# A change to a kernel

A Trainium2 kernel in Tile. Each change is traced through the code before it is run; then its result is given, and at the end why.

## The inputs

From the reference program:

~~~python
D_MODEL = 1024
BATCH = 1
SEQ = 256
DEPTH = 2
GRID_W = 64
CTX_LEN = 256
N_ADA = 9
D_FF = 2816
NORM_EPS = 1e-6
RET_HEADS = 8
RET_QK_DIM = 64
RET_V_DIM = 128
RET_CHUNK = 128
RET_ROPE_BASE = 10000.0
ATT_HEADS = 8
ATT_KV_HEADS = 2
ATT_HEAD_DIM = 64
ATT_GROUP = ATT_HEADS // ATT_KV_HEADS
WINDOW = 128
ATT_BLOCK = 128
ROPE_BASE = 10000.0
RWKV_HEADS = 8
RWKV_HEAD_DIM = 64
DECAY_LORA = 64
AAA_LORA = 64
MV_LORA = 32
GATE_LORA = 128
RWKV_GN_EPS = 64e-5
RWKV_DECAY_SCALE = 0.6065306597126334
RET_QK_W = RET_HEADS * RET_QK_DIM
RET_V_W = RET_HEADS * RET_V_DIM
ATT_Q_W = ATT_HEADS * ATT_HEAD_DIM
ATT_KV_W = ATT_KV_HEADS * ATT_HEAD_DIM
RWKV_W = RWKV_HEADS * RWKV_HEAD_DIM
RWKV_SPLITS = (RWKV_W, RWKV_W, RWKV_W, DECAY_LORA, DECAY_LORA, AAA_LORA, AAA_LORA, GATE_LORA)
RWKV_IN = sum(RWKV_SPLITS)
N_BRANCH = 3
IN_SPLITS = (RET_QK_W, RET_QK_W, RET_V_W, RET_V_W, ATT_Q_W, ATT_KV_W, ATT_KV_W, RWKV_IN, N_BRANCH * D_MODEL)
N_IN = sum(IN_SPLITS)
~~~

The reference program's inputs, by name, type and shape:

~~~text
x: float32 [1, 256, 1024]
c: float32 [1, 1024]
ctx: float32 [1, 256, 1024]
c_ctx: float32 [1024]
ada_w: float32 [2, 1024, 9216]
ada_b: float32 [2, 9216]
norm_w: float32 [2, 3, 1024]
ffn1_w_in: float32 [2, 1024, 5632]
ffn1_w_out: float32 [2, 2816, 1024]
ffn2_w_in: float32 [2, 1024, 5632]
ffn2_w_out: float32 [2, 2816, 1024]
mix_w_in: float32 [2, 1024, 8832]
ret_decay_logit: float32 [2, 2, 8]
att_q_norm: float32 [2, 64]
att_k_norm: float32 [2, 64]
att_sink: float32 [2, 8]
rwkv_shift: float32 [2, 3, 1920]
rwkv_w0: float32 [2, 2, 512]
rwkv_w_up: float32 [2, 2, 64, 512]
rwkv_a0: float32 [2, 2, 512]
rwkv_a_up: float32 [2, 2, 64, 512]
rwkv_g_up: float32 [2, 128, 512]
rwkv_k_k: float32 [2, 512]
rwkv_k_a: float32 [2, 512]
rwkv_r_k: float32 [2, 8, 64]
rwkv_v0: float32 [1, 512]
rwkv_v_down: float32 [1, 1024, 32]
rwkv_v_up: float32 [1, 32, 512]
rwkv_gn_w: float32 [2, 512]
rwkv_gn_b: float32 [2, 512]
w_branch_ret: float32 [2, 1024, 1024]
w_branch_att: float32 [2, 512, 1024]
w_branch_rwkv: float32 [2, 512, 1024]
w_out: float32 [2, 1024, 1024]
~~~

## The kernel

This version passes the check below. Parts that the changes do not touch are left out, as marked.

~~~python
import numpy as np
from contextlib import ExitStack
import concourse.bass as bass
import concourse.tile as tile
from concourse import mybir
F32 = mybir.dt.float32
F32R = mybir.dt.float32r
BF16 = mybir.dt.bfloat16
I32 = mybir.dt.int32
AF = mybir.ActivationFunctionType
ALU = mybir.AluOpType
AX = mybir.AxisListType
PSUM = bass.MemoryType.PSUM
DRAM = bass.MemoryType.DRAM
D = 1024
KT = 8
FT = 22
# ... lines 18 to 23 stand in the diff
def grp(src, n0):
    return [(src, kt, n0 + j) for kt in range(KT) for j in range(2)]
def plan_ffn(wi, wo):
    out = []
    for hf in range(2):
        for p in range(hf * HF, hf * HF + HF):
            out.append((f"g{p}", fm(wi, p)))
            out.append((f"u{p}", fm(wi, FT + p)))
# ... lines 32 to 58 stand in the diff
    for n in range(KT):
# ... lines 60 to 66 stand in the diff
    def take(s, key):
        k, b = s.plan[s.at]
        assert k == key, (k, key)
        s.at += 1
        r = list(range(s.pos, s.pos + len(b)))
# ... lines 72 to 91 stand in the diff
    pp = es.enter_context(tc.tile_pool(name="pp", bufs=1, space=PSUM))
    dp = es.enter_context(tc.tile_pool(name="dp", bufs=1, space=DRAM))
# ... lines 94 to 102 stand in the diff
        if dbg is not None and name in dbg:
            SP.dma_start(out=O[name], in_=ap)
    def const(name):
        t = mk(list(I[name].shape), "c_" + name)
        SP.dma_start(out=t, in_=I[name])
        return t
    CS = (slice(0, 256), slice(256, 512))
    def span(S):
        return slice(S[0] * 256, S[-1] * 256 + 256)
    ident = const("ident")
# ... lines 113 to 117 left out
        PE.matmul(o, w[0], h[0], start=start, stop=False)
        PE.matmul(o, w[0], h[1], start=False, stop=False)
        PE.matmul(o, w[1], h[0], start=False, stop=stop)
    def rsqrt(y, x):
        p, n = x.shape
        p0 = RS0[0]
        a = mk([128, 64], "rs_i", 2, I32)[p0:p0 + p, :n]
        b = mk([128, 64], "rs_t", 2)[p0:p0 + p, :n]
        V.tensor_scalar(a, x.bitcast(I32), 1, None, ALU.logical_shift_right)
        V.tensor_scalar(y.bitcast(I32), a, -1.0, float(0x5f3759df), ALU.mult, ALU.add)
        for _ in range(3):
            V.tensor_tensor(b, y, y, ALU.mult)
            V.scalar_tensor_tensor(b, b, -0.5, x, ALU.mult, ALU.mult)
            V.scalar_tensor_tensor(y, b, 1.5, y, ALU.add, ALU.mult)
    RS0 = [0]
    st = {}
    def split(dst, src, scale=None):
        if scale is None:
            A.copy(dst[0], src)
            V.tensor_sub(dst[1], src, dst[0].bitcast(F32))
        else:
            A.activation(dst[0], src, AF.Copy, scale=scale)
            V.scalar_tensor_tensor(dst[1], src, scale, dst[0].bitcast(F32), ALU.mult, ALU.subtract)
# ... lines 141 to 153 left out
        raw = mk([128, 1024], "m", 4)
        SP.dma_start(out=raw, in_=I["ada"][l, m * 8 + kt])
# ... lines 156 to 173 left out
    def norm(l, j, base, S, fine=None):
        tt = [q for s in S for q in (2 * s, 2 * s + 1)]
        ssq = st["ssq"]
        p1 = ps("mm")
# ... lines 178 to 184 left out
        bc = ps("mm")
        for q in tt:
            PE.matmul(bc[:, q * 128:q * 128 + 128], rs[:, q:q + 1].to_broadcast([128, 128]), ident, start=True, stop=True)
        sc = mk([128, 8, 2], "nA", 2)
# ... lines 189 to 191 left out
        H = []
# ... lines 193 to 206 left out
    def hl(h, c):
        return h[:, 0, c], h[:, 1, c]
    def dense(W, key, H, c, o):
        bl = W.take(key)
        for j, t in enumerate(bl):
            mm3(o[:, c], W.get(t), hl(H[j], c), j == 0, j == len(bl) - 1)
# ... lines 213 to 219 stand in the diff
        tasks = list(tasks)
        per = -(-len(tasks) // 20)
        for hf in range(2):
            hid = []
            for j in range(HF):
                p = hf * HF + j
                pg, pu = ps("mm"), ps("mm")
                dense(W, f"g{p}", H, c, pg)
                dense(W, f"u{p}", H, c, pu)
# ... lines 229 to 235 stand in the diff
                    t()
                tasks = tasks[per:]
            if hf == 0:
                V.tensor_scalar(gate, mods[l, base + 2], 0.5, None, ALU.mult)
            for n in range(KT):
                po = ps("mm")
# ... lines 242 to 253 left out
    def layer_consts(l, st):
        vec = mk([128, 85], "vec", 1)
        SP.dma_start(out=vec, in_=I["vec"][l])
        st["vec"] = vec
        rv = mk([128, 152], "rowv", 1)
        SP.dma_start(out=rv, in_=I["rowv"][l].partition_broadcast(128))
# ... lines 260 to 264 left out
        A.activation(u, u, AF.Exp, scale=-1.0)
# ... lines 266 to 274 left out
        lg = mk([128, 16], "lg", 1)
        V.scalar_tensor_tensor(lg, q, -2.0, u, ALU.mult, ALU.add)
        lg256 = mk([128, 16], "lg256", 1)
# ... lines 278 to 287 stand in the diff
        for g in range(4):
            SP.dma_start(out=rot[g * 32:g * 32 + 32, c], in_=q[(g ^ 1) * 32:(g ^ 1) * 32 + 32, c])
        V.tensor_tensor(q[:, c], q[:, c], st["cos"][:, c], ALU.mult)
        V.tensor_tensor(rot[:, c], rot[:, c], st["sin"][:, c], ALU.mult)
        V.tensor_tensor(q[:, c], q[:, c], rot[:, c], ALU.add)
        return q
    def ret_decay(h, st):
# ... lines 295 to 311 stand in the diff
        dense(W, f"rq{p}", H, c, o)
        q = rope_fm(o, c, st)
        o = ps("mm")
        dense(W, f"rk{p}", H, full, o)
# ... lines 316 to 318 left out
        for half in range(2):
            o = ps("mm")
# ... lines 321 to 324 left out
            ov = o.rearrange("p (a d) -> p a d", d=128)
            mu = mk([128, 4], "mu", 2)
            V.tensor_reduce(mu, ov, axis=AX.X, op=ALU.add)
            V.tensor_scalar(mu, mu, -1.0 / 1024, None, ALU.mult)
# ... lines 329 to 375 stand in the diff
        c = span(S)
        for n in range(KT):
            o = ps("mm")
            dense(W, f"bra{n}", outs[:4], c, o)
            if n % 2 == 0:
                M.append(mk([128, 2, 512], "m", 4))
            A.copy(m_view(M, n, c), o[:, c])
    def gate(W, key, H, c):
        o = ps("mm")
# ... lines 385 to 388 left out
    def ret_branch_b(W, H, outs, S, M, n):
        c = span(S)
        g = gate(W, f"gr{n}", H, c)
        o = ps("mm")
        dense(W, f"brb{n}", outs[4:], c, o)
        m = m_view(M, n, c)
        V.tensor_tensor(m, m, o[:, c], ALU.add)
        V.scalar_tensor_tensor(m, g[:, c], 1.0, m, ALU.add, ALU.mult)
    def branch(W, gk, bk, H, outs, S, M, n):
        c = span(S)
        g = gate(W, gk, H, c)
        o = ps("mm")
        dense(W, bk, outs, c, o)
        V.scalar_tensor_tensor(g[:, c], g[:, c], 1.0, o[:, c], ALU.add, ALU.mult)
# ... lines 403 to 409 stand in the diff
        rv = st["rowv"]
        V.tensor_scalar(rv[:, 24:88], rv[:, 24:88], 0.125, None, ALU.mult)
        st["sink"], st["wq"], st["wk"] = rv[:, 16:24], rv[:, 24:88], rv[:, 88:152]
        st["tab"] = []
        for j, w in enumerate((st["wq"], st["wk"])):
            tb = ph[:, 384 + j * 256:640 + j * 256].rearrange("p (x t f) -> p x t f", x=4, t=2)
            w1 = w[:, 0:32].unsqueeze(1).to_broadcast([128, 2, 32])
            w2 = w[:, 32:64].unsqueeze(1).to_broadcast([128, 2, 32])
            V.tensor_tensor(tb[:, 0], tr[:, 0], w1, ALU.mult)
            V.tensor_tensor(tb[:, 1], tr[:, 1], w2, ALU.mult)
            V.tensor_tensor(tb[:, 2], tr[:, 1], w1, ALU.mult)
            V.tensor_tensor(tb[:, 3], tr[:, 0], w2, ALU.mult)
            st["tab"].append(tb)
    def att_tok(W, H, bl, half):
        o = ps("mm")
# ... lines 425 to 429 left out
    def qk_norm(o, nh, half, j, st):
        nc_ = nh * 64
        src = o.rearrange("p (t x) -> p t x", t=2)[:, :, 0:nc_]
# ... lines 433 to 435 left out
        ss = mk([128, 2, 4], "ass", 2)
        rr = mk([128, 2, 4], "arr", 2)
# ... lines 438 to 467 left out
    def att_kv(W, H, st):
        bl = W.take("akv")
        kt_ = ps("mm")
        vt = ft()
        for half in range(2):
            o = att_tok(W, H, bl, half)
            z = qk_norm(o, 2, half, 1, st)
            for t in range(2):
                q = half * 2 + t
                PE.transpose(kt_[:, q * 128:q * 128 + 128], z[:, t * 256:t * 256 + 128], ident)
                A.copy(vt[:, q * 128:q * 128 + 128], o[:, t * 256 + 128:t * 256 + 256])
        kT = ft()
        A.copy(kT, kt_)
        st["kT"], st["v"] = kT, vt
    def att_q(W, H, grp_, S, st, outs):
        bl = W.take(f"aq{grp_}")
        c = span(S)
        qT = [ft(), ft()]
        for half in S:
            o = att_tok(W, H, bl, half)
            z = qk_norm(o, 4, half, 0, st)
            pt = ps("mm")
            for pr in range(2):
                for t in range(2):
                    PE.transpose(pt[:, pr * 256 + t * 128:pr * 256 + t * 128 + 128], z[:, t * 256 + pr * 128:t * 256 + pr * 128 + 128], ident)
            for pr in range(2):
                A.copy(qT[pr][:, CS[half]], pt[:, pr * 256:pr * 256 + 256])
        for pr in range(2):
            att_pair(2 * grp_ + pr, qT[pr], S, st, outs)
    def att_pair(pj, q, S, st, outs):
        c = span(S)
        kT, v = st["kT"], st["v"]
        po = ps("mm")
        for qt in range(c.start // 128, 4):
            qs = slice(qt * 128, qt * 128 + 128)
            n = 256 if qt < 2 else 512
            for hh in range(2):
                hb = slice(64 * hh, 64 * hh + 64)
                sk = st["sink"][:, pj * 2 + hh:pj * 2 + hh + 1]
                sc = ps("mm")
# ... lines 508 to 511 left out
                sm = mk([128, 4], "asm", 4)
# ... lines 513 to 520 left out
                pt = ps("mm")
# ... lines 522 to 528 left out
        ro = mk([128, 2, 512], "ro", 4, F32R)
# ... lines 530 to 539 left out
        V.scalar_tensor_tensor(d[:, :, 0:255], s[:, :, 1:256], w[:, 2:3], d[:, :, 0:255], ALU.mult, ALU.add)
    def rw_consts():
# ... lines 542 to 548 stand in the diff
            ub.append([mk([128, 128], f"ub{d}{b}") for b in range(2)])
            for t in ub[-1]:
# ... lines 551 to 557 stand in the diff
        hb = mk([128, 4, 8], "hvec", 1)
        V.tensor_scalar(hb[:, 0], vec[:, 45:53], 0.5, None, ALU.mult)
        V.tensor_scalar(hb[:, 1], vec[:, 53:61], 0.5, None, ALU.mult)
        V.tensor_scalar(hb[:, 2, 0:4], vec[:, 65:69], 0.5, None, ALU.mult)
# ... lines 562 to 564 left out
        lo = []
        for j, (k, c) in enumerate((("wd", full), ("ad", full), ("gd", span(S)))):
            o = ps("mm")
# ... lines 568 to 576 left out
        if l > 0:
            bl = W.take("vd")
            o = ps("mm")
# ... lines 580 to 583 left out
            vd = mk([32, 512], "vd", 1)
            A.copy(vd, o[0:32])
            st["vd"] = vd
    def rw_cols(W, H, l, p, S, st, vf):
        c = span(S)
        full = slice(0, 512)
        R = {}
        vec = st["vec"]
        lw = mk([128, 3, 128], "lora", 1)
        SP.dma_start(out=lw, in_=I["lora"][l, p])
        st["wup"], st["aup"], st["gup"] = lw[:, 0], lw[:, 1], lw[:, 2]
# ... lines 595 to 601 stand in the diff
        if l == 0:
            SP.dma_start(out=vf[p], in_=v)
        else:
            o = ps("rp")
# ... lines 606 to 617 left out
        A.activation(kk, k, AF.Copy, scale=kks)
        A.activation(sq, k, AF.Square, scale=kks)
        o = ps("rp")
        for t in range(4):
            PE.matmul(o[:, 2 * t:2 * t + 2], sq[:, t * 128:t * 128 + 128], st["bones"][:, 0:128:64], start=True, stop=True)
        ss, n = mk([128, 8], "kss", 1), mk([128, 8], "kn", 1)
# ... lines 624 to 626 left out
        nb = ps("rp")
        for t in range(4):
            for h in range(2):
                PE.matmul(nb[64 * h:64 * h + 64, t * 128:t * 128 + 128], n[:, 2 * t + h:2 * t + h + 1].to_broadcast([128, 64]), ident, start=True, stop=True)
        V.tensor_tensor(kk, kk, nb, ALU.mult)
# ... lines 632 to 638 stand in the diff
        rt = lambda: mk([128, 2, 256], "rt", 8)
        ts, ta = rt(), rt()
        for d in range(2):
            rows = slice(64 * d, 64 * d + 64)
            o = ps("rp")
            PE.matmul(o[:, 0:256], st["wup"][rows], st["tw"][rows, c], start=True, stop=True)
            PE.matmul(o[:, 256:512], st["aup"][rows], st["ad"][rows, c], start=True, stop=True)
            A.activation(ts[:, d], o[:, 0:256], AF.Tanh, scale=0.5, bias=hb[:, 0, 4 * d + p:4 * d + p + 1])
# ... lines 647 to 662 stand in the diff
            Pd = ch(P[:, d])
            if want_y:
                V.tensor_tensor(ar[:, d, :, 1], ch(r[:, c]), Pd, ALU.mult)
# ... lines 666 to 672 left out
        A.activation(kd, ta, AF.Identity, scale=hb[:, 2, p:p + 1], bias=hb[:, 2, 4 + p:5 + p])
# ... lines 674 to 678 left out
        X["pc"], X["ar"] = pc, ar
        if want_y:
            t = rt()
# ... lines 682 to 692 stand in the diff
        for q in range(4):
            PE.matmul(o[0:64, q * 128:q * 128 + 128], v[:, c.start + q * 64:c.start + q * 64 + 64], st["cm"], start=True, stop=True)
        ov = o.rearrange("p (c d) -> p c d", c=4)
        A.copy(ve[0:64, 0], ov[0:64])
        A.copy(ve[0:64, 1], ov[0:64])
        for h in range(2):
# ... lines 699 to 777 stand in the diff
        for j in range(4):
            for d in range(2):
                q = j if d == 0 else 3 - j
                U = R["U"][d]
                x = ps("rx")
# ... lines 783 to 785 left out
                rr = mk([64, 128], "rr", 2)
                A.activation(rr, x[0:64, 0:128], AF.Copy, scale=-1.0)
                for h in range(2):
                    hs = slice(64 * h, 64 * h + 64)
                    PE.matmul(x[64:128, 128 + 64 * h:192 + 64 * h], tg[0:64, d, h, q], rr[:, hs], start=True, stop=True)
                V.tensor_copy(ve[64:128, d, q], x[64:128, 128:256])
                if want_u or j < 3:
# ... lines 793 to 798 left out
                    for h in range(2):
                        hs = slice(64 * h, 64 * h + 64)
# ... lines 801 to 806 left out
                if want_y:
                    for h in range(2):
                        hs = slice(q * 128 + 64 * h, q * 128 + 64 * h + 64)
# ... lines 810 to 819 left out
    def rw_out(l, p, s, st, ya, X, out):
        c = CS[s]
        vec = st["vec"]
        y = ya[64:128].rearrange("p c (h d) -> p (c h) d", d=64)
        sqt = mk([128, 512], "rt", 8)
        sq = sqt[64:128].rearrange("p (u d) -> p u d", d=64)
        A.activation(sq, y, AF.Square)
        sst, rrt = mk([128, 8], "yss", 1), mk([128, 8], "yrr", 1)
        ss, rr = sst[64:128], rrt[64:128]
        V.tensor_reduce(ss, sq, axis=AX.X, op=ALU.add)
        V.tensor_scalar(ss, ss, 1.0 / 64, 64e-5, ALU.mult, ALU.add)
        RS0[0] = 64
        rsqrt(rr, ss)
        RS0[0] = 0
        V.tensor_tensor(sq, y, rr.unsqueeze(2).to_broadcast([64, 8, 64]), ALU.mult)
        o = ps("rp")
        for q in range(4):
            PE.transpose(o[:, q * 64:q * 64 + 64], sqt[64:128, q * 128:q * 128 + 128], ident[64:128, 64:128])
        PE.matmul(o[:, 256:512], st["gup"], st["sg"][:, c], start=True, stop=True)
        t = out[:, c]
# ... lines 840 to 877 stand in the diff
            split(hl(ro, c), t[:, c])
            ros.append(ro)
        for n in range(KT):
            branch(W, f"gw{n}", f"brw{n}", H, ros, S, M, n)
# ... lines 882 to 895 left out
            o = ps("mm")
# ... lines 897 to 902 left out
    vf = dp.tile([4, 128, 512], F32, name="vf", tag="vf")
    for l in range(2):
        S = both if l == 0 else lat
        def tasks(ll, ms):
            return [lambda m=m, kt=kt: ada_tile(ll, m, kt) for m in ms for kt in range(KT)]
        if l == 0:
# ... lines 909 to 911 left out
            H = norm(0, 0, 0, both, fine)
            tk = tasks(0, range(2, 9))
        else:
            H = norm(1, 0, 0, both)
            ada_cond()
            tk = tasks(1, range(5, 9))
        W = Weights(nc, mk, I[f"w{l}a"], plan_ffn("f1i", "f1o"))
        ffn(l, 0, W, H, both, tk)
        H = norm(l, 1, 3, both)
        if not RC:
            RC.update(rw_consts())
# ... lines 923 to 929 stand in the diff
        tk = []
        if l == 0:
            ada_cond()
            tk = tasks(1, range(5))
        W = Weights(nc, mk, I[f"w{l}c"], plan_ffn("f2i", "f2o"))
        ffn(l, 6, W, H, S, tk, last=(l == 1))
# ... lines 936 to 943 stand in the diff
    c = {"ident": np.eye(128, dtype=f)}
    hb = np.arange(128) // 64
    same = (hb[:, None] == hb[None]).astype(f)
# ... lines 947 to 949 left out
    mg = np.zeros((128, 2, 128), f)
    for d in range(2):
        before = (t[:, None] < t[None]) if d == 0 else (t[:, None] > t[None])
        incl = before | np.eye(64, dtype=bool)
        mg[0:64, d, 0:64] = before
# ... lines 955 to 969 stand in the diff
    a = np.concatenate([row.astype(f)[:, None] * i16, col.astype(f)[:, None] * i16], 1)
    tab = np.stack([np.cos(a), np.sin(a)]).reshape(2, 2, 128, 32).transpose(2, 0, 1, 3).reshape(128, 128)
    q, kk = np.arange(128)[:, None], np.arange(128)[None]
# ... lines 973 to 975 left out
def arrange(x, c, ctx, c_ctx, ada_w, ada_b, norm_w, ffn1_w_in, ffn1_w_out, ffn2_w_in, ffn2_w_out, mix_w_in,
# ... lines 977 to 987 left out
    cols = np.arange(mix_w_in.shape[2])
# ... lines 989 to 1011 left out
    I = {n: nc.dram_tensor(n, a.shape, mybir.dt.from_np(a.dtype), kind="ExternalInput").ap() for n, a in arrays.items()}
# ... lines 1013 to 1018 left out
~~~

## The check

Each version is built for the chip and then run in the instruction-level simulator with its race detector on. The run must end, and the outputs must be finite and agree with the reference within bounds. A version can fail by a data race, a semaphore race, a deadlock, NaN or inf, wrong values, a read of memory that it has not written, or a refusal by the build. The simulator fills memory that was never written with NaN and refuses most reads of bytes that still belong to an earlier tile. Tile gives a tile its slot at its first write; tiles of one tag take their slots in the order in which the code first writes them, while other ready work may be reordered; a deadlock over slots is found when the kernel is built. The race detector takes semaphore waits and drains, with what follows from them, as order. Queue order serves between TensorE's matmuls and transposes, except in the row-tile case below; on another engine it does not order a compute instruction's write after an earlier compute instruction's read, whatever the distance. It also counts as data races, when nothing orders them, two engines on one PSUM bank and 32-partition quadrant, reads included; two matmuls from different row tiles of one tiling mode into one bank and quadrant; and two Pool instructions in which different Q7 cores both read or both write the same 16 partitions, the cores being counted from each operand's start partition. A wait on an engine's compute instruction covers its earlier compute instructions. Most reads of SBUF or PSUM bytes last written under another tensor's name are refused, padding included.

## Change 1, to the kernel above

~~~diff
--- before.py
+++ after.py
@@ -18,6 +18,7 @@
 HF = 11
 EPS = 1e-6
 RCOL = 3840
+PB = 4
 DECAY = 0.6065306597126334
 def fm(src, n0, k=KT, k0=0):
     return [(src, kt, n0) for kt in range(k0, k0 + k)]
@@ -32,27 +33,35 @@
         for n in range(KT):
             out.append((f"o{hf}.{n}", fm(wo, n, HF, hf * HF)))
     return out
-RW_AT = (0, 2, 5, 6)
+ORDER = ["lo A0 P0 H0 H1 B0 A1 P1 H2 H3 ba B1 A2 P2 H4 H5 B2 A3 P3 H6 H7 bb kv B3 q0 q1 ga",
+         "lo A0 P0 H0 H1 B0 A1 P1 H2 H3 ba B1 A2 P2 H4 H5 B2 A3 P3 H6 H7 bb kv B3 q0 q1 ga"]
 def plan_mix(l):
     r0 = RCOL // 128
-    out = [("wd", fm("mix", r0 + 12)), ("ad", fm("mix", r0 + 13)), ("gd", fm("mix", r0 + 14))]
-    if l > 0:
-        out.append(("vd", [("vd", 0, 0), ("vd", 0, 1)]))
-    def rwcols(p):
-        return [(f"r{p}", fm("mix", r0 + p)), (f"k{p}", fm("mix", r0 + 4 + p)), (f"v{p}", fm("mix", r0 + 8 + p))]
-    def ret(p):
-        return [(f"rq{p}", fm("mix", p)), (f"rk{p}", fm("mix", 4 + p)), (f"rv{p}", grp("mix", 8 + 2 * p)),
-                (f"rg{2 * p}", fm("mix", 16 + 2 * p)), (f"rg{2 * p + 1}", fm("mix", 17 + 2 * p))]
-    fill = [ret(0), ret(1), [(f"bra{n}", fm("wret", n, 4, 0)) for n in range(KT)], ret(2), ret(3),
-            [e for n in range(KT) for e in ((f"gr{n}", fm("mix", 45 + n)), (f"brb{n}", fm("wret", n, 4, 4)))],
-            [("akv", grp("mix", 28)), ("aq0", grp("mix", 24)), ("aq1", grp("mix", 26))],
-            [e for n in range(KT) for e in ((f"ga{n}", fm("mix", 53 + n)), (f"bat{n}", fm("watt", n, 4)))]]
-    p = 0
-    for j, f in enumerate(fill):
-        while p < 4 and RW_AT[p] == j:
-            out += rwcols(p)
-            p += 1
-        out += f
+    out = []
+    for w in ORDER[l].split():
+        k, j = w[0], w[1:]
+        if w == "lo":
+            out += [("wd", fm("mix", r0 + 12)), ("ad", fm("mix", r0 + 13)), ("gd", fm("mix", r0 + 14))]
+            if l > 0:
+                out.append(("vd", [("vd", 0, 0), ("vd", 0, 1)]))
+        elif k == "A":
+            p = int(j)
+            out += [(f"r{p}", fm("mix", r0 + p)), (f"k{p}", fm("mix", r0 + 4 + p)), (f"v{p}", fm("mix", r0 + 8 + p))]
+        elif k == "P":
+            p = int(j)
+            out += [(f"rq{p}", fm("mix", p)), (f"rk{p}", fm("mix", 4 + p)), (f"rv{p}", grp("mix", 8 + 2 * p))]
+        elif k == "H":
+            out.append((f"rg{j}", fm("mix", 16 + int(j))))
+        elif w == "ba":
+            out += [(f"bra{n}", fm("wret", n, 4, 0)) for n in range(KT)]
+        elif w == "bb":
+            out += [e for n in range(KT) for e in ((f"gr{n}", fm("mix", 45 + n)), (f"brb{n}", fm("wret", n, 4, 4)))]
+        elif w == "kv":
+            out.append(("akv", grp("mix", 28)))
+        elif k == "q":
+            out.append((f"aq{j}", grp("mix", 24 + 2 * int(j))))
+        elif w == "ga":
+            out += [e for n in range(KT) for e in ((f"ga{n}", fm("mix", 53 + n)), (f"bat{n}", fm("watt", n, 4)))]
     for n in range(KT):
         out.append((f"gw{n}", fm("mix", 61 + n)))
         out.append((f"brw{n}", fm("wrw", n, 4)))
@@ -60,7 +69,8 @@
         out.append((f"wo{n}", fm("wout", n)))
     return out
 class Weights:
-    def __init__(s, nc, mk, ap, plan):
+    def __init__(s, nc, mk, ap, plan, pool=False):
+        s.pool = pool
         s.nc, s.mk, s.ap, s.plan = nc, mk, ap, plan
         s.n = sum(len(b) for _, b in plan)
         s.at, s.pos, s.cur = 0, 0, {}
@@ -72,20 +82,29 @@
         s.pos += len(b)
         return r
     def get(s, t, n=1):
-        p = t // 8
+        p = t // PB
         if p not in s.cur:
             nc = s.nc
-            cols = min(8, s.n - p * 8) * 128
-            raw = s.mk([128, 1024], "raw", 2)
-            nc.sync.dma_start(out=raw[:, :cols], in_=s.ap[p * 131072:p * 131072 + 128 * cols].rearrange("(p c) -> p c", p=128))
-            hi = s.mk([128, 1024], "whi", 2, F32R)
-            lo = s.mk([128, 1024], "wlo", 2, F32R)
+            cols = min(PB, s.n - p * PB) * 128
+            more = not s.pool and p % 3 > 0
+            raw = s.mk([128, 512], "rr_r", 4) if more else s.mk([128, PB * 128], "raw", 2)
+            o = p * PB * 16384
+            nc.sync.dma_start(out=raw[:, :cols], in_=s.ap[o:o + 128 * cols].rearrange("(p c) -> p c", p=128))
+            if more:
+                w = s.mk([128, 2, 512], "ro", 4, F32R)
+                hi, lo = w[:, 0], w[:, 1]
+            else:
+                hi = s.mk([128, PB * 128], "whi", 2, F32R)
+                lo = s.mk([128, PB * 128], "wlo", 2, F32R)
             nc.scalar.copy(hi[:, :cols], raw[:, :cols])
-            nc.vector.tensor_sub(lo[:, :cols], raw[:, :cols], hi[:, :cols].bitcast(F32))
+            if s.pool:
+                nc.gpsimd.scalar_tensor_tensor(lo[:, :cols], raw[:, :cols], 1.0, hi[:, :cols].bitcast(F32), ALU.mult, ALU.subtract)
+            else:
+                nc.vector.tensor_sub(lo[:, :cols], raw[:, :cols], hi[:, :cols].bitcast(F32))
             s.cur = {q: v for q, v in s.cur.items() if q == p - 1}
             s.cur[p] = (hi, lo)
         hi, lo = s.cur[p]
-        c = (t % 8) * 128
+        c = (t % PB) * 128
         return hi[:, c:c + 128 * n], lo[:, c:c + 128 * n]
 def body(nc, tc, I, O, es, dbg=None):
     sb = es.enter_context(tc.tile_pool(name="sb", bufs=1))
@@ -94,9 +113,9 @@
     V, A, G, PE, SP = nc.vector, nc.scalar, nc.gpsimd, nc.tensor, nc.sync
     def mk(shape, tag, bufs=1, dt=F32):
         return sb.tile(shape, dt, name=tag, tag=tag, bufs=bufs)
-    PB = {"mm": 4, "rp": 1, "rx": 2, "ry": 1}
+    NB = {"mm": 4, "rp": 1, "rx": 2, "ry": 1}
     def ps(tag):
-        return pp.tile([128, 512], F32, name="ps_" + tag, tag=tag, bufs=PB[tag])
+        return pp.tile([128, 512], F32, name="ps_" + tag, tag=tag, bufs=NB[tag])
     def ft():
         return mk([128, 512], "ft", 8)
     def dump(name, ap):
@@ -213,7 +232,7 @@
     def residual(n, o, gate, S):
         for s in S:
             V.scalar_tensor_tensor(xs[n][:, CS[s]], o[:, CS[s]], gate[:, n, s:s + 1], xs[n][:, CS[s]], ALU.mult, ALU.add)
-    HTAG = ["ar", "kA", "kbT", "gk", "tg", "ve", "at"] + ["ro"] * 4
+    HTAG = ["ar", "ar", "kbT", "kbT", "gk", "gk", "tg", "tg", "kA", "kA", "ve"]
     def ffn(l, base, W, H, S, tasks, last=False):
         c = span(S)
         gate = mk([128, 8, 2], "gate", 2)
@@ -229,7 +248,7 @@
                 sg = ft()
                 A.activation(sg[:, c], pg[:, c], AF.Silu)
                 V.tensor_tensor(sg[:, c], sg[:, c], pu[:, c], ALU.mult)
-                h = mk([128, 2, 512], HTAG[j], 4 if HTAG[j] == "ro" else 1, F32R)
+                h = mk([128, 2, 512], HTAG[j], HTAG.count(HTAG[j]), F32R)
                 split(hl(h, c), sg[:, c])
                 hid.append(h)
                 for t in tasks[:per]:
@@ -278,10 +297,9 @@
         V.tensor_scalar(lg256, lg, 256.0, None, ALU.mult)
         st["lg"], st["lg256"] = lg, lg256
     def ret_consts(st):
-        ph = mk([128, 2176], "ph", 1)
+        ph = mk([128, 1408], "ph", 1)
         SP.dma_start(out=ph, in_=I["retc"])
-        st["dpos"], st["dneg"], st["dd"] = ph[:, 0:384], ph[:, 384:768], ph[:, 768:1152]
-        st["cos"], st["sin"] = ph[:, 1152:1664], ph[:, 1664:2176]
+        st["dd"], st["cos"], st["sin"] = ph[:, 0:384], ph[:, 384:896], ph[:, 896:1408]
     def rope_fm(o, c, st):
         q, rot = ft(), ft()
         A.copy(q[:, c], o[:, c])
@@ -295,17 +313,18 @@
         lg, lg256 = st["lg"], st["lg256"]
         dt = mk([128, 2, 384], "dt", 1)
         e = ft()[:, 0:384]
-        A.activation(e, st["dpos"], AF.Copy, scale=lg[:, h:h + 1])
-        V.scalar_tensor_tensor(e, st["dneg"], lg[:, 8 + h:9 + h], e, ALU.mult, ALU.add)
+        nl = mk([128, 1], "nl", 2)
+        V.tensor_scalar(nl, lg[:, 8 + h:9 + h], -1.0, None, ALU.mult)
+        V.tensor_scalar(e, st["dd"], 0.0, lg[:, h:h + 1], ALU.max, ALU.mult)
+        V.tensor_scalar(dt[:, 1], st["dd"], 0.0, nl, ALU.min, ALU.mult)
+        V.tensor_tensor(e, e, dt[:, 1], ALU.add)
         A.activation(dt[:, 0], e, AF.Exp)
         V.tensor_tensor(dt[:, 0, 128:256], dt[:, 0, 128:256], ident, ALU.add)
-        nl = mk([128, 1], "nl", 2)
-        V.tensor_scalar(nl, lg[:, 8 + h:9 + h], -1.0, None, ALU.mult)
         A.activation(dt[:, 1], st["dd"], AF.Exp, scale=lg[:, h:h + 1], bias=lg256[:, h:h + 1])
         A.activation(e, st["dd"], AF.Exp, scale=nl, bias=lg256[:, 8 + h:9 + h])
         V.tensor_tensor(dt[:, 1], dt[:, 1], e, ALU.add)
         return dt
-    def ret_pair(W, H, p, S, st, outs):
+    def ret_proj(W, H, p, S, st):
         c = span(S)
         full = slice(0, 512)
         o = ps("mm")
@@ -329,47 +348,50 @@
             vt = ft()
             V.scalar_tensor_tensor(vt.rearrange("p (a d) -> p a d", d=128), ov, 0.125, mu.unsqueeze(2).to_broadcast([128, 4, 128]), ALU.mult, ALU.add)
             v.append(vt)
-        for j in range(2):
-            h = 2 * p + j
-            hb = slice(64 * j, 64 * j + 64)
-            dt = ret_decay(h, st)
-            po = ps("mm")
-            for i in range(4):
-                n = slice(0, 512) if (i < 2 and len(S) == 2) else CS[1]
-                sc = ps("mm")
-                PE.matmul(sc[:, n], k[hb, i * 128:i * 128 + 128], q[hb, n], start=True, stop=True)
-                sm = ft()
-                d0 = 128 - 128 * (i % 2)
-                if n.start == 0:
-                    V.tensor_tensor(sm.rearrange("p (a t) -> p a t", a=2), sc.rearrange("p (a t) -> p a t", a=2), dt[:, :, d0:d0 + 256], ALU.mult)
-                else:
-                    V.tensor_tensor(sm[:, n], sc[:, n], dt[:, 1 if i < 2 else 0, d0:d0 + 256], ALU.mult)
-                for t in range(n.start // 128, 4):
-                    ts = slice(t * 128, t * 128 + 128)
-                    PE.matmul(po[:, ts], sm[:, ts], v[i // 2][:, (i % 2) * 256 + j * 128:(i % 2) * 256 + j * 128 + 128],
-                              start=(i == 0 and ts.start == n.start), stop=(i == 3 and t == 3))
-            ss = mk([128, 4], "rss", 2)
-            t0 = c.start // 128
-            y = ft()
-            for t in range(t0, 4):
-                A.activation(y[:, t * 128:t * 128 + 128], po[:, t * 128:t * 128 + 128], AF.Square, accum_out=ss[:, t:t + 1])
-            V.tensor_scalar(ss[:, t0:], ss[:, t0:], 1.0 / 128, EPS, ALU.mult, ALU.add)
-            rr = mk([128, 4], "rrr", 2)
-            rsqrt(rr[:, t0:], ss[:, t0:])
-            V.tensor_tensor(y[:, c].rearrange("p (t d) -> p t d", d=128), po[:, c].rearrange("p (t d) -> p t d", d=128),
-                            rr[:, t0:].unsqueeze(2).to_broadcast([128, 4 - t0, 128]), ALU.mult)
-            yt = ps("mm")
-            for t in range(t0, 4):
-                PE.transpose(yt[:, t * 128:t * 128 + 128], y[:, t * 128:t * 128 + 128], ident)
-            og = ps("mm")
-            dense(W, f"rg{h}", H, c, og)
-            g = ft()
-            A.activation(g[:, c], og[:, c], AF.Tanh, scale=0.5)
-            V.scalar_tensor_tensor(g[:, c], g[:, c], 1.0, og[:, c], ALU.add, ALU.mult)
-            V.tensor_tensor(g[:, c], g[:, c], yt[:, c], ALU.mult)
-            ro = mk([128, 2, 512], "ro", 4, F32R)
-            split(hl(ro, c), g[:, c], 0.5)
-            outs.append(ro)
+        st["ret"] = q, k, v
+    def ret_head(W, H, h, S, st, outs):
+        c = span(S)
+        j = h % 2
+        q, k, v = st["ret"]
+        hb = slice(64 * j, 64 * j + 64)
+        dt = ret_decay(h, st)
+        po = ps("mm")
+        for i in range(4):
+            n = slice(0, 512) if (i < 2 and len(S) == 2) else CS[1]
+            sc = ps("mm")
+            PE.matmul(sc[:, n], k[hb, i * 128:i * 128 + 128], q[hb, n], start=True, stop=True)
+            sm = ft()
+            d0 = 128 - 128 * (i % 2)
+            if n.start == 0:
+                V.tensor_tensor(sm.rearrange("p (a t) -> p a t", a=2), sc.rearrange("p (a t) -> p a t", a=2), dt[:, :, d0:d0 + 256], ALU.mult)
+            else:
+                V.tensor_tensor(sm[:, n], sc[:, n], dt[:, 1 if i < 2 else 0, d0:d0 + 256], ALU.mult)
+            for t in range(n.start // 128, 4):
+                ts = slice(t * 128, t * 128 + 128)
+                PE.matmul(po[:, ts], sm[:, ts], v[i // 2][:, (i % 2) * 256 + j * 128:(i % 2) * 256 + j * 128 + 128],
+                          start=(i == 0 and ts.start == n.start), stop=(i == 3 and t == 3))
+        ss = mk([128, 4], "rss", 2)
+        t0 = c.start // 128
+        y = ft()
+        for t in range(t0, 4):
+            A.activation(y[:, t * 128:t * 128 + 128], po[:, t * 128:t * 128 + 128], AF.Square, accum_out=ss[:, t:t + 1])
+        V.tensor_scalar(ss[:, t0:], ss[:, t0:], 1.0 / 128, EPS, ALU.mult, ALU.add)
+        rr = mk([128, 4], "rrr", 2)
+        rsqrt(rr[:, t0:], ss[:, t0:])
+        V.tensor_tensor(y[:, c].rearrange("p (t d) -> p t d", d=128), po[:, c].rearrange("p (t d) -> p t d", d=128),
+                        rr[:, t0:].unsqueeze(2).to_broadcast([128, 4 - t0, 128]), ALU.mult)
+        yt = ps("mm")
+        for t in range(t0, 4):
+            PE.transpose(yt[:, t * 128:t * 128 + 128], y[:, t * 128:t * 128 + 128], ident)
+        og = ps("mm")
+        dense(W, f"rg{h}", H, c, og)
+        g = ft()
+        A.activation(g[:, c], og[:, c], AF.Tanh, scale=0.5)
+        V.scalar_tensor_tensor(g[:, c], g[:, c], 1.0, og[:, c], ALU.add, ALU.mult)
+        V.tensor_tensor(g[:, c], g[:, c], yt[:, c], ALU.mult)
+        ro = mk([128, 2, 512], "ro", 4, F32R)
+        split(hl(ro, c), g[:, c], 0.5)
+        outs.append(ro)
     def m_view(M, n, c):
         return M[n // 2][:, n % 2, c]
     def ret_branch_a(W, outs, S, M):
@@ -403,7 +425,7 @@
         m = m_view(M, n, c)
         V.tensor_tensor(m, m, g[:, c], ALU.add)
     def att_consts(st):
-        ph = mk([128, 2176], "ph", 1)
+        ph = mk([128, 1408], "ph", 1)
         SP.dma_start(out=ph[:, 0:384], in_=I["attc"])
         tr = ph[:, 0:128].rearrange("p (c t f) -> p c t f", c=2, t=2)
         st["amask"] = ph[:, 128:384].rearrange("p (a k) -> p a k", a=2)
@@ -542,7 +564,8 @@
         bones = const("bones")
         cm = const("cm")
         mg = const("mg")
-        rst = const("rst")
+        one = mk([128, 64], "one64")
+        V.memset(one, 1.0)
         ks = const("kscale")
         ub = []
         for d in range(2):
@@ -551,7 +574,7 @@
                 V.memset(t, 0.0)
         vbd = mk([128, 4, 128], "vbd")
         V.memset(vbd, 0.0)
-        return dict(bones=bones, cm=cm, mg=mg, rst=rst, ks=ks, ub=ub, vbd=vbd)
+        return dict(bones=bones, cm=cm, mg=mg, one=one, ks=ks, ub=ub, vbd=vbd)
     def rw_lora(W, H, l, S, st):
         full = slice(0, 512)
         vec = st["vec"]
@@ -595,7 +618,7 @@
         for j, (k, cc) in enumerate((("r", c), ("k", full), ("v", full))):
             o = ps("mm")
             dense(W, f"{k}{p}", H, cc, o)
-            t = mk([128, 512], "rkv", 3)
+            t = mk([128, 512], "rr_" + k, {"r": 4, "k": 1, "v": 2}[k])
             conv(o, 4 * j + p, cc, st, t)
             R[k] = t
         r, k, v = R["r"], R["k"], R["v"]
@@ -632,7 +655,7 @@
         R["kk"] = kk
         R["U"] = [None, None]
         return R
-    def rw_prep(l, p, s, R, st, want_y, X):
+    def rw_prep(l, p, s, R, st, want_y, X, off, ad_):
         c = CS[s]
         hb = st["hb"]
         r, k, v, kk = R["r"], R["k"], R["v"], R["kk"]
@@ -647,16 +670,19 @@
             A.activation(ta[:, d], o[:, 256:512], AF.Tanh, scale=0.5, bias=hb[:, 1, 4 * d + p:4 * d + p + 1])
         V.tensor_scalar(ts, ts, 0.5, 0.5, ALU.mult, ALU.add)
         L = rt()
-        V.tensor_tensor_scan(L[:, 0], st["rst"], ts[:, 0], 0.0, ALU.mult, ALU.add)
-        V.tensor_tensor_scan(L[:, 1, ::-1], st["rst"], ts[:, 1, ::-1], 0.0, ALU.mult, ALU.add)
+        for q in range(4):
+            e = q * 64 + 63
+            V.tensor_tensor_scan(L[:, 0, e - 63:e + 1], st["one"], ts[:, 0, e - 63:e + 1], 0.0, ALU.mult, ALU.add)
+            rev = slice(e, e - 64 if q else None, -1)
+            V.tensor_tensor_scan(L[:, 1, rev], st["one"], ts[:, 1, rev], 0.0, ALU.mult, ALU.add)
         P, iP = rt(), rt()
         A.activation(P, L, AF.Exp, scale=-DECAY)
         A.activation(iP, L, AF.Exp, scale=DECAY)
         pc = mk([128, 2, 4], "pc", 2)
         G.tensor_copy(pc[:, 0], P[:, 0, 63::64])
         G.tensor_copy(pc[:, 1], P[:, 1, 0::64])
-        ar = mk([128, 2, 4, 2, 64], "ar", 1)
-        kb = mk([128, 2, 4, 2, 64], "kA", 1)
+        ar = mk([128, 2, 4, 2, 64], "ar", 2)
+        kb = mk([128, 2, 4, 2, 64], "kA", 2)
         ch = lambda t: t.rearrange("p (c t) -> p c t", t=64)
         kkc = ch(kk[:, c])
         for d in range(2):
@@ -682,11 +708,90 @@
             V.tensor_tensor(t[:, 0], kd[:, 0], kd[:, 1], ALU.add)
             V.tensor_tensor(t[:, 0], t[:, 0], r[:, c], ALU.mult)
             V.tensor_scalar(t[:, 0], t[:, 0], st["vec"][:, 69 + p:70 + p], None, ALU.mult)
+        kbT = mk([128, 2, 4, 128], "kbT", 2)
+        for d in range(2):
             o = ps("rp")
-            PE.matmul(o[:, 0:256], st["bones"], t[:, 0], start=True, stop=True)
-            bv = mk([128, 256], "bv", 1)
-            V.tensor_tensor(bv, o[:, 0:256], v[:, c], ALU.mult)
-            X["bv"] = bv
+            for q in range(4):
+                PE.transpose(o[:, q * 128:q * 128 + 128], kb[:, d, q].rearrange("p a t -> p (a t)"), ident)
+            A.activation(kbT[:, d].rearrange("p c x -> p (c x)"), o, AF.Copy, scale=st["ks"])
+        X["kbT"] = kbT
+        gk = mk([128, 2, 4, 128], "gk", 2)
+        tg = mk([128, 2, 2, 4, 64], "tg", 2)
+        mg = st["mg"]
+        dg, dr = mk([64, 2, 8, 32], "rt", 8), mk([64, 8, 32], "rt", 8)
+        for d in (1, 0):
+            for h in range(2):
+                hs = slice(64 * h, 64 * h + 64)
+                u = slice(4 * h, 4 * h + 4)
+                o = ps("rx")
+                ov = o.rearrange("p (c x) -> p c x", c=4)
+                n = 128 if want_y else 64
+                for q in range(4):
+                    PE.matmul(ov[:, q, 0:n], kb[hs, d, q].rearrange("p a t -> p (a t)"), ar[hs, d, q].rearrange("p a t -> p (a t)")[:, 0:n], start=True, stop=True)
+                for b in range(2):
+                    bs = slice(32 * b, 32 * b + 32)
+                    A.activation((dr if d else dg[:, 0])[bs, u], ov[64 + 32 * b:96 + 32 * b, :, bs], AF.Copy, scale=-0.5)
+                A.activation(off[32 * d:32 * d + 32, s, u], ov[64 + 32 * d:96 + 32 * d, :, 32 - 32 * d:64 - 32 * d], AF.Copy, scale=-0.5)
+                V.tensor_tensor(gk[hs, d, :, 0:n], ov[0:64, :, 0:n], mg[0:64, d, 0:n].unsqueeze(1).to_broadcast([64, 4, n]), ALU.mult)
+                if want_y:
+                    V.tensor_tensor(tg[64:128, d, h], ov[64:128, :, 64:128], mg[64:128, d, 64:128].unsqueeze(1).to_broadcast([64, 4, 64]), ALU.mult)
+            if d:
+                V.transpose(dg[:, 1].rearrange("p u t -> p (u t)"), dr.rearrange("p u t -> p (u t)"))
+        X["gk"], X["tg"] = gk, tg
+        for b in range(2):
+            SP.dma_start(out=ad_[b, s].rearrange("d u r t -> r (d u) t"), in_=dg[32 * b:32 * b + 32].rearrange("p d u t -> p (d u) t"))
+        X["t"] = t if want_y else None
+    def rw_inverse(ad_):
+        acc = mk([128, 32, 32], "kA", 2)
+        for g in range(2):
+            SP.dma_start(out=acc[g * 64:g * 64 + 64], in_=ad_.rearrange("b s d u r t -> (b s d u) r t"))
+        tt = mk([128, 16, 32], "tt", 1)
+        SP.dma_start(out=tt, in_=I["i0"])
+        tm = mk([128, 16, 16], "tm", 1)
+        for j in range(31):
+            n, m = 31 - j, j // 2 + 1
+            t = tm.rearrange("p a b -> p (a b)")[:, 0:m * n].rearrange("p (a b) -> p a b", a=m)
+            G.tensor_tensor(t, acc[:, j, j + 1:32].unsqueeze(1).to_broadcast([128, m, n]), tt[:, 0:m, j:j + 1].to_broadcast([128, m, n]), ALU.mult)
+            G.tensor_tensor(tt[:, 0:m, j + 1:32], tt[:, 0:m, j + 1:32], t, ALU.add)
+        td = dp.tile([64, 16, 2, 32], F32, name="td", tag="td", bufs=2)
+        for g in range(2):
+            SP.dma_start(out=td[:, :, g], in_=tt[g * 64:g * 64 + 64])
+        return td
+    def rw_merge(X, off, td):
+        z = mk([64, 2, 2, 8, 32], "kA", 2)
+        for b in range(2):
+            SP.dma_start(out=z[32 * b:32 * b + 32].rearrange("p s d u t -> p (s d u) t"), in_=td[32 * b:32 * b + 32].rearrange("u j g i -> (j g) u i"))
+        tn, xm = mk([64, 2, 8, 32], "rt", 8), mk([64, 2, 8, 32], "rt", 8)
+        fl = lambda t: t.rearrange("p s u t -> p (s u t)")
+        uu = lambda t: t.rearrange("p h c t -> p (h c) t")
+        V.transpose(tn[0:32].rearrange("p s u t -> p s (u t)"), z[0:32, :, 0].rearrange("p s u t -> p s (u t)"))
+        for s in range(2):
+            tg = X[s]["tg"]
+            for b in range(2):
+                bs = slice(32 * b, 32 * b + 32)
+                A.copy(uu(tg[bs, 0])[:, :, bs], z[bs, s, 0])
+                V.transpose(uu(tg[bs, 1])[:, :, bs], z[bs, s, 1])
+                os_ = slice(32 - 32 * b, 64 - 32 * b)
+                G.memset(uu(tg[os_, b])[:, :, bs], 0.0)
+        o, o2 = ps("rx"), ps("rx")
+        ov = o.rearrange("p (s u x) -> p s u x", s=2, x=32)
+        o2v = o2.rearrange("p (s u x) -> p s u x", s=2, x=32)
+        ab = (slice(0, 32), slice(32, 64))
+        for d in range(2):
+            a, b = ab[d], ab[1 - d]
+            for s in range(2):
+                for u in range(8):
+                    PE.matmul(ov[b, s, u], off[a, s, u], tn[a, s, u] if d == 0 else z[a, s, 1, u], start=True, stop=True)
+            (A.copy if d else V.tensor_copy)(xm[b], ov[b])
+        for d in range(2):
+            a, b = ab[d], ab[1 - d]
+            for s in range(2):
+                for u in range(8):
+                    PE.matmul(o2v[a, s, u], xm[b, s, u], uu(X[s]["tg"][b, d])[:, u, b], start=True, stop=True)
+                (A.copy if d else V.tensor_copy)(uu(X[s]["tg"][a, d])[:, :, b], o2v[a, s])
+    def rw_vals(s, R, st, want_y, X):
+        c = CS[s]
+        v = R["v"]
         ve = mk([128, 2, 4, 128], "ve", 1)
         vb = st["vbd"]
         o = ps("rp")
@@ -699,79 +804,15 @@
             hs = slice(64 * h, 64 * h + 64)
             V.tensor_copy(vb[hs, :, hs], ov[0:64, :, hs])
         X["ve"], X["vb"] = ve, vb
-        kbT = mk([128, 2, 4, 128], "kbT", 1)
-        for d in range(2):
+        if want_y:
             o = ps("rp")
-            for q in range(4):
-                PE.transpose(o[:, q * 128:q * 128 + 128], kb[:, d, q].rearrange("p a t -> p (a t)"), ident)
-            A.activation(kbT[:, d].rearrange("p c x -> p (c x)"), o, AF.Copy, scale=st["ks"])
-        X["kbT"] = kbT
-        gk = mk([128, 2, 4, 128], "gk", 1)
-        tg = mk([128, 2, 2, 4, 64], "tg", 1)
-        at = mk([64, 2, 2, 4, 64], "at", 1)
-        mg = st["mg"]
-        for d in range(2):
-            for h in range(2):
-                hs = slice(64 * h, 64 * h + 64)
-                o = ps("rx")
-                ov = o.rearrange("p (c x) -> p c x", c=4)
-                n = 128 if want_y else 64
-                for q in range(4):
-                    PE.matmul(ov[:, q, 0:n], kb[hs, d, q].rearrange("p a t -> p (a t)"), ar[hs, d, q].rearrange("p a t -> p (a t)")[:, 0:n], start=True, stop=True)
-                V.tensor_tensor(gk[hs, d, :, 0:n], ov[0:64, :, 0:n], mg[0:64, d, 0:n].unsqueeze(1).to_broadcast([64, 4, n]), ALU.mult)
-                if want_y:
-                    V.tensor_tensor(tg[64:128, d, h], ov[64:128, :, 64:128], mg[64:128, d, 64:128].unsqueeze(1).to_broadcast([64, 4, 64]), ALU.mult)
-                A.activation(at[:, d, h], ov[64:128, :, 0:64], AF.Copy, scale=-0.5)
-        X["gk"], X["tg"] = gk, tg
-        atb = mk([64, 512], "rt", 8)
-        V.transpose(atb, at[:, 1].rearrange("p h c t -> p (h c t)"))
-        ad_ = dp.tile([64, 2, 512], F32, name="ad_", tag="ad_", bufs=2)
-        SP.dma_start(out=ad_[:, 0], in_=at[:, 0].rearrange("p h c t -> p (h c t)"))
-        SP.dma_start(out=ad_[:, 1], in_=atb)
-        acc = mk([128, 32, 32], "kA", 1)
-        av = ad_.rearrange("s d (u t) -> s (d u) t", t=64)
-        for b in range(2):
-            for g in range(4):
-                src = av[b * 32:b * 32 + 32, :, b * 32:b * 32 + 32].rearrange("s c t -> c s t")
-                SP.dma_start(out=acc[b * 64 + g * 16:b * 64 + g * 16 + 16], in_=src)
-        V.memset(acc.rearrange("p s t -> p (s t)")[:, 0:1024:33], 1.0)
-        tt = mk([128, 8, 32], "tt", 1)
-        SP.dma_start(out=tt, in_=I["i0"])
-        tm = mk([128, 8, 32], "tm", 1)
-        for i in range(1, 32):
-            V.tensor_tensor(tm[:, :, 0:i + 1], tt[:, :, 0:i + 1], acc[:, 0:i + 1, i].unsqueeze(1).to_broadcast([128, 8, i + 1]), ALU.mult)
-            V.tensor_reduce(tt[:, :, i], tm[:, :, 0:i + 1], axis=AX.X, op=ALU.add)
-        td = dp.tile([2, 4, 16, 8, 32], F32, name="td", tag="td", bufs=2)
-        SP.dma_start(out=td.rearrange("b g c j i -> (b g c) j i"), in_=tt)
-        tn = mk([64, 2, 2, 4, 64], "kA", 1)
-        V.memset(tn, 0.0)
-        V.memset(tg[0:64, 0], 0.0)
-        for b in range(2):
-            for d in range(2):
-                dst = (tg if d == 0 else tn)[b * 32:b * 32 + 32, d].rearrange("p h c t -> p (h c) t")[:, :, b * 32:b * 32 + 32]
-                for g in range(4):
-                    SP.dma_start(out=dst[g * 8:g * 8 + 8], in_=td[b, g, d * 8:d * 8 + 8].rearrange("c j i -> j c i"))
-        fl = lambda t: t.rearrange("p h c t -> p (h c t)")
-        V.transpose(fl(tn[:, 0]), fl(tg[0:64, 0]))
-        V.transpose(fl(tg[0:64, 1]), fl(tn[:, 1]))
-        o, o2 = ps("rx"), ps("rx")
-        xm = mk([64, 2, 2, 4, 32], "xm", 1)
-        for d in range(2):
-            a, b = (slice(0, 32), slice(32, 64)) if d == 0 else (slice(32, 64), slice(0, 32))
-            ov = o.rearrange("p (u x) -> p u x", x=32)
-            o2v = o2.rearrange("p (u x) -> p u x", x=32)
-            for h in range(2):
-                for q in range(4):
-                    PE.matmul(ov[b, h * 4 + q], at[a, d, h, q, b], tn[a, d, h, q, a], start=True, stop=True)
-            A.copy(xm[b, d].rearrange("p h c x -> p (h c) x"), ov[b, 0:8])
-            for h in range(2):
-                for q in range(4):
-                    PE.matmul(o2v[a, h * 4 + q], xm[b, d, h, q], tg[b, d, h, q, b], start=True, stop=True)
-            A.copy(tg[a, d].rearrange("p h c t -> p (h c) t")[:, :, b], o2v[a, 0:8])
-        return X
+            PE.matmul(o[:, 0:256], st["bones"], X["t"][:, 0], start=True, stop=True)
+            bv = mk([128, 256], "bv", 1)
+            V.tensor_tensor(bv, o[:, 0:256], v[:, c], ALU.mult)
+            X["bv"] = bv
     def rw_chain(l, p, s, R, st, want_y, want_u, X):
         pc, ar, ve, vb, kbT, gk, tg = (X[n] for n in ("pc", "ar", "ve", "vb", "kbT", "gk", "tg"))
-        ya = mk([128, 4, 128], "ya", 1) if want_y else None
+        ya = mk([128, 4, 128], "rt", 8) if want_y else None
         seen = set()
         yp = ps("ry") if want_y else None
         n = 128 if want_y else 64
@@ -840,38 +881,56 @@
         A.activation(t, o[:, 0:256], AF.Identity, scale=vec[:, 73 + p:74 + p], bias=vec[:, 77 + p:78 + p])
         V.tensor_tensor(t, t, X["bv"], ALU.add)
         V.tensor_tensor(t, t, o[:, 256:512], ALU.mult)
-    def rw_pair(W, H, l, p, S, st, vf, outs):
+    def rw_front(W, H, l, p, S, st, vf, outs):
         R = rw_cols(W, H, l, p, S, st, vf)
-        out = mk([128, 512], "rwo", 4)
-        outs.append(out)
+        outs.append(R["r"])
+        X = [{}, {}]
+        off = mk([64, 2, 8, 32], "off", 1)
+        ad_ = dp.tile([2, 2, 2, 8, 32, 32], F32, name="ad_", tag="ad_", bufs=2)
         for s in range(2):
-            want_y = s in S
-            X = {}
-            rw_prep(l, p, s, R, st, want_y, X)
-            ya = rw_chain(l, p, s, R, st, want_y, s == 0, X)
-            if want_y:
-                rw_out(l, p, s, st, ya, X, out)
+            rw_prep(l, p, s, R, st, s in S, X[s], off, ad_)
+        st["rw"] = R, X, off, rw_inverse(ad_)
+    def rw_back(l, p, S, st):
+        R, X, off, td = st["rw"]
+        rw_merge(X, off, td)
+        for s in range(2):
+            rw_vals(s, R, st, s in S, X[s])
+            ya = rw_chain(l, p, s, R, st, s in S, s == 0, X[s])
+            if s in S:
+                rw_out(l, p, s, st, ya, X[s], R["r"])
     RC = {}
     def mix(l, W, H, S, vf):
         c = span(S)
         st = dict(RC)
         st["ui"] = [0, 0]
         layer_consts(l, st)
-        rw_lora(W, H, l, S, st)
-        ret_consts(st)
         M, ret_o, att_o, rw_o = [], [], [], []
-        fill = [lambda: ret_pair(W, H, 0, S, st, ret_o), lambda: ret_pair(W, H, 1, S, st, ret_o),
-                lambda: ret_branch_a(W, ret_o, S, M),
-                lambda: ret_pair(W, H, 2, S, st, ret_o), lambda: ret_pair(W, H, 3, S, st, ret_o),
-                lambda: [ret_branch_b(W, H, ret_o, S, M, n) for n in range(KT)],
-                lambda: (att_consts(st), att_kv(W, H, st), att_q(W, H, 0, S, st, att_o), att_q(W, H, 1, S, st, att_o)),
-                lambda: [branch(W, f"ga{n}", f"bat{n}", H, att_o, S, M, n) for n in range(KT)]]
-        p = 0
-        for j, f in enumerate(fill):
-            while p < 4 and RW_AT[p] == j:
-                rw_pair(W, H, l, p, S, st, vf, rw_o)
-                p += 1
-            f()
+        for w in ORDER[l].split():
+            k, j = w[0], w[1:]
+            if w == "lo":
+                rw_lora(W, H, l, S, st)
+                ret_consts(st)
+            elif k == "A":
+                rw_front(W, H, l, int(j), S, st, vf, rw_o)
+            elif k == "B":
+                rw_back(l, int(j), S, st)
+            elif k == "P":
+                ret_proj(W, H, int(j), S, st)
+            elif k == "H":
+                ret_head(W, H, int(j), S, st, ret_o)
+            elif w == "ba":
+                ret_branch_a(W, ret_o, S, M)
+            elif w == "bb":
+                for n in range(KT):
+                    ret_branch_b(W, H, ret_o, S, M, n)
+            elif w == "kv":
+                att_consts(st)
+                att_kv(W, H, st)
+            elif k == "q":
+                att_q(W, H, int(j), S, st, att_o)
+            elif w == "ga":
+                for n in range(KT):
+                    branch(W, f"ga{n}", f"bat{n}", H, att_o, S, M, n)
         ros = []
         for t in rw_o:
             ro = mk([128, 2, 512], "ro", 4, F32R)
@@ -923,7 +982,7 @@
         xd = dp.tile([8, 128, 512], F32, name="xd", tag="xd", bufs=2)
         for kt in range(KT):
             SP.dma_start(out=xd[kt], in_=xs[kt])
-        W = Weights(nc, mk, I[f"w{l}b"], plan_mix(l))
+        W = Weights(nc, mk, I[f"w{l}b"], plan_mix(l), True)
         ms = mix(l, W, H, S, vf)
         mix_out(l, W, ms, S, xd)
         H = norm(l, 2, 6, S)
@@ -936,8 +995,8 @@
 def pack(plan, mats):
     blocks = [mats[s][k * 128:k * 128 + 128, n * 128:n * 128 + 128] for _, bl in plan for s, k, n in bl]
     out = []
-    for j in range(0, len(blocks), 8):
-        out.append(np.concatenate(blocks[j:j + 8], axis=1).reshape(-1))
+    for j in range(0, len(blocks), PB):
+        out.append(np.concatenate(blocks[j:j + PB], axis=1).reshape(-1))
     return np.concatenate(out)
 def shape_consts():
     f = np.float32
@@ -955,15 +1014,14 @@
         mg[0:64, d, 64:] = incl
         mg[64:, d, 64:] = incl * f(0.5)
     c["mg"] = mg
-    c["rst"] = np.broadcast_to((np.arange(256) % 64 != 0).astype(f), (128, 256)).copy()
-    g = (np.arange(128) % 64) // 16
-    c["i0"] = (np.arange(32)[None, None] == (g[:, None] * 8 + np.arange(8)[None])[:, :, None]).astype(f)
+    g = np.arange(128) // 64
+    c["i0"] = (np.arange(32)[None, None] == (g[:, None] + 2 * np.arange(16)[None])[:, :, None]).astype(f)
     c["kscale"] = np.where(np.arange(128) < 64, 1.0, 0.5).astype(f)[:, None]
     dd = (np.arange(384)[None] - 128 - np.arange(128)[:, None]).astype(f)
     inv = np.power(f(10000.0), -(np.arange(32, dtype=f) / f(32)))
     ang = np.arange(512, dtype=f)[None] * inv[:, None]
     cos, sin = np.cos(ang), np.sin(ang)
-    c["retc"] = np.concatenate([np.maximum(dd, 0), np.maximum(-dd, 0), dd, np.tile(cos, (4, 1)),
+    c["retc"] = np.concatenate([dd, np.tile(cos, (4, 1)),
                                 np.concatenate([-sin, sin, -sin, sin], 0)], 1).astype(f)
     i16 = np.power(f(10000.0), -(np.arange(16, dtype=f) / f(16)))
     row, col = np.repeat(np.arange(4), 64), np.arange(256) % 64
~~~

### Trace

1. Hunks in order.
 - `PB = 4` is a new module constant. `ORDER` replaces `RW_AT`; `plan_mix` follows its words.
 - `Weights` loads 4 blocks instead of 8. Its tags are `raw`, `whi`, `wlo`, and outside the mix also `rr_r` and `ro`. A `pool` flag moves the low-part subtraction to Pool.
 - The body's `PB` becomes `NB`. `HTAG` is now ar, kbT, gk, tg, kA twice each and ve once.
 - `ph` shrinks to 1408 and `ret_decay` forms its exponent from `dd`. `ret_pair` splits into `ret_proj` and `ret_head`.
 - `rst` gives way to `one`; `rkv` becomes `rr_r` 4, `rr_k` 1, `rr_v` 2.
 - `rw_prep` handles both halves with doubled tags and writes `off`, `dg`, `dr`, `ad_`. New functions are `rw_inverse` (Pool), `rw_merge` and `rw_vals`, and `rw_front` and `rw_back` in the place of `rw_pair`.
 - `ya` moves to `rt`. `rwo` goes and `R["r"]` takes its place. `pack`, `i0` and `retc` follow.

2. Plan against consumption. `take` asserts the key. "lo" lists wd, ad, gd, then vd, as `rw_lora` takes them; A gives r, k, v; P gives rq, rk, rv; H gives one rg. `mix` walks the same `ORDER`. H0 to H3 precede ba, and H4 to H7 precede bb. Keys match.

3. Pack arithmetic. Pack p starts at p·4·16384 = p·65536 and holds 128·512 elements; `pack` joins `PB` blocks. Could `get(t, n=2)` cross a pack? All keys have 8, 4, 2 or 16 blocks, so t is even for a pair. t%4 is 0 or 2, and 2·128+256 = 512 fits. A 16-block key now spans 4 or 5 packs while `cur` keeps two. `att_tok` called for the second half misses and reloads the pack. Holding several packs at once would already have failed under the old size: in layer 1 the two vd blocks offset these keys, so they spanned three old packs over two slots. This closes.

4. `lo` on Pool: `scalar_tensor_tensor(lo, raw, 1.0, hi, mult, subtract)` gives raw − hi. All operands are in SBUF, so the PSUM ban does not apply. The Trainium skill does not say whether Pool takes this form; some build risk remains.

5. Slots for outer tiles. In the FFN, `ro` and `rr_r` supply two packs of three with at most two live, against 4 slots. In the mix, r0 to r3 fill `rr_r` until the final `split`, and `W` there uses `raw`. `HTAG` sums to 11 = `HF`, with the same bufs values as the mix uses. `ro` holds H0–H3, freed by ba, then H4–H7, freed by bb, then att, then `ros`. No fifth is live.

6. Slots in the recurrent part. A1 follows B0 in `ORDER`, so two of ar, kbT, gk, tg and pc suffice. `kA` takes kb(0), kb(1), then `acc`: kb is read only by transposes and matmuls in `rw_prep`, so a slot comes free; `z` then follows. `rt` retains both `t` tiles into B, where tn, xm, ya and sqt join: six of eight. In the second prep, visible ts, ta, L, P, iP, `t`, the kept `t`, and kd if it uses `rt`, make at most eight even if none is freed; left-out lines may add short-lived ones. `lw` has one buffer and its gup slice is read in B before the next A.

7. SBUF bytes per partition. ph −3072; raw, whi, wlo −12288; five doubled tags +20480; at −4096; rkv and rwo to rr_* 0; ya −2048; xm −2048; rst to one −768; tt +1024; off +2048. The sum is −768. Space closes.

8. Retention decay: `max(dd,0)*lg` plus `min(dd,0)*(−lg_b)` equals the former dpos·lg + dneg·lg_b. `retc` is 384+512+512 = 1408. Att tables end at 896.

9. Scan. q=0: e=63, forward 0:64 and reverse `slice(63, None, -1)`. q=1: 127 down to 64. q=3: 255 down to 192. With ones and initial 0.0, each is a chunk cumulative sum, as the reset mask gave. `one` is memset in `rw_consts`.

10. Diagonal and off blocks. d=1 first fills all 64 rows and 8 u of `dr`, transposed by 32×32 into `dg[:,1]`; d=0 fills `dg[:,0]`. `off` rows 0:32 take ov[64:96, :, 32:64], rows 32:64 take ov[96:128, :, 0:32], the old `at[a,…,b]`. The DMA writes every (b,s,d,u,r,t) of `ad_`, so `acc` reads only written bytes.

11. Inverse. j=0: n=31, m=1, column 0 times acc[0,1:32]. j=14: m=8, n=17, 136 elements. j=15: 128. j=30: m=16, n=1. All fit 256 in `tm`. Row g+2a is nonzero at column j only for a ≤ j//2, which m covers. Column j is final when used, so the recurrence T[i] = sum T[j]·acc[j,i] is preserved; skipping the diagonal replaces the former ones. Every operand starts at partition 0, so each Q7 core meets its own rows; the RAW and WAR on `tm` and `tt` are tracked tile accesses.

12. Merge. `td` is (u, j, g, i), and "(j g)" gives row 2j+g, matching `i0`. `z` covers rows 0:64. Diagonals of tg are copied for d=0 and transposed for d=1, the zero blocks are tg[32:64,0,…,0:32] and tg[0:32,1,…,32:64], and the corners come from `o2v`: all four blocks per d are written before the chain. The Pool memsets start at 32 and 0. `tn` rows 32:64 are neither written nor read.

13. Are there row-tile collisions in `o`? d=0 uses operand rows 0:32 into quadrant 1; d=1 uses rows 32:64 into quadrant 0. `o2` has the reverse pairing. Each bank and quadrant sees one row tile. The PSUM page of the Trainium skill says different quadrants of a bank may be accessed together. Within a quadrant, the copy of s=0 and the matmuls of s=1 touch one tile's bank and are serialised.

14. Output into `R["r"]`: r is last read in `rw_prep`, for ar and `t`; `rw_vals` uses only v and `X["t"]`, so `rw_out` may overwrite r[:, c]. In layer 1, with only s=1, `split` reads only c. `X["t"]` None is guarded by `want_y`.

15. Weighing. No fault follows from the printed lines. The riskiest new access is the chain's read of tg[0:64] without the old whole memset; the copy, transpose, two memsets and `o2v` copies fill it. Residual risk lies in builder acceptance of the Pool operation, the reversed slices and the 3-D transposes. A pass is the forecast.

Verdict before the run: it passes the check (chance of passing: 73 in 100).

### Result

The version was refused by the build.

~~~text
ValueError: I-3303: Engine Pool is invalid for TensorScalarPtr instruction. Must be DVE. A scalar_tensor_tensor runs only on the Vector engine (DVE), and the compiler refuses the program. Use nc.vector.scalar_tensor_tensor
  line 911, in mix: rw_lora(W, H, l, S, st)
  line 591, in rw_lora: dense(W, k, H, c, o)
  line 231, in dense: mm3(o[:, c], W.get(t), hl(H[j], c), j == 0, j == len(bl) - 1)
  line 101, in get: nc.gpsimd.scalar_tensor_tensor(lo[:, :cols], raw[:, :cols], 1.0, hi[:, :cols].bitcast(F32), ALU.mult, ALU.subtract)
~~~

## Trying a fix

Step 4 left the build risk open but did not find the fault. The message names a TensorScalarPtr instruction on engine Pool and says that a scalar_tensor_tensor runs only on DVE. The mix builds its `Weights` with `pool` True, so the first pack fetched by `rw_lora` through `dense` and `get` (lines 911, 591, 231) reaches the changed line 101, `nc.gpsimd.scalar_tensor_tensor`. That line set the refusal off. The multiplication by 1.0 does nothing; only raw minus hi is wanted. A repair must supply that difference in a form that Pool takes. Sending it to `nc.vector` would undo the change's aim, so it becomes a two-input `tensor_tensor`, which `rw_inverse` also issues on Pool. No other printed Pool call uses the refused form.

~~~diff
--- before.py
+++ after.py
@@ -99,5 +99,5 @@
             nc.scalar.copy(hi[:, :cols], raw[:, :cols])
             if s.pool:
-                nc.gpsimd.scalar_tensor_tensor(lo[:, :cols], raw[:, :cols], 1.0, hi[:, :cols].bitcast(F32), ALU.mult, ALU.subtract)
+                nc.gpsimd.tensor_tensor(lo[:, :cols], raw[:, :cols], hi[:, :cols].bitcast(F32), ALU.subtract)
             else:
                 nc.vector.tensor_sub(lo[:, :cols], raw[:, :cols], hi[:, :cols].bitcast(F32))
~~~

The patched line keeps operands, engine and result, and no longer asks Pool for the refused instruction. Operands are in SBUF and start at partition 0, so within this instruction no Pool core crosses another's rows, and no tile or slot is added. The build stopped early in the first mix, so `rw_merge`, the reversed scans, the multi-dimensional transposes and the slot counts of `rt` and `kA` remain untested. A hidden fault there is the main risk; a pass is somewhat likelier. Chance of passing: 66 in 100.

The patched version passed the check.

The run confirms that Pool takes the `tensor_tensor` subtract with a `F32R` output, and that nothing which the refusal had hidden fails the check, the slots of `rt` and `kA` and the new merge included. The patched version was not run on a chip. The patch cures the fault for the check: the refused instruction is gone. It adds no order and gives up no part of the change.

## Why change 1 failed

The rule that decides is the one in the build's message: a `scalar_tensor_tensor` belongs to the Vector engine alone. Where its operands lie and which slots they hold play no part. Before the change no printed Pool call had this form, and the low part came from `nc.vector.tensor_sub`, on the engine that also takes the fused form. The weights of the FFN still come that way, since they keep `pool=False`.

On a chip. The build refuses this version, so no program exists and nothing reaches a chip.

The trace in hindsight. Step 4 stopped short. It checked only the arithmetic and that the operands lie in SBUF, and left open whether the engine takes the instruction. Step 15 then forecast a pass over that open point.

The printed code gave a warning, though not the rule: every other printed `scalar_tensor_tensor` is issued on `V`, while Pool's other printed compute calls are `G.tensor_copy`, `G.tensor_tensor` and `G.memset`. The Trainium skill's GPSIMD page names elementwise `TENSOR_TENSOR`, `memset` and `tensor_copy` for this engine. A pairing of engine and instruction with no other printed example deserved a larger share of the risk. The patched version uses a form that this page names.

Step 3 also errs in a detail: "All keys have 8, 4, 2 or 16 blocks" holds for the mix plan, but `fm(wo, n, HF, hf * HF)` gives the FFN's output keys 11 blocks each. The paired lists are those from `grp` and the two `vd` blocks, which only the mix plan uses, so its conclusion on pairs does not depend on this.

Step 6 miscounts too: `dg` and `dr` in `rw_prep` also carry the tag `rt`, so its list for the second prep comes to ten with `kd`, not "at most eight even if none is freed". The eight slots rely on earlier tiles being freed, and the patched version's pass shows that they suffice. Neither slip bears on the refusal.

To carry over. When a change moves an instruction to another engine, check that the engine takes that very instruction, not only that its operands are in a memory it reaches: `scalar_tensor_tensor` is refused on Pool, while a plain `tensor_tensor` subtract passes there.
